# A change to a kernel

A Trainium2 kernel in raw Bass. Each change is traced through the code before it is run; then its result is given, and at the end why.

## The inputs

From the reference program:

~~~python
D_MODEL = 1024
BATCH = 1
SEQ = 2048
DEPTH = 1
DEC_BATCH = 8
DEC_SEQ = 1
PAST_LEN = 16384
PAGE_SIZE = 128
HEAD_DIM = 128
RET_HEADS = 4
RET_W = RET_HEADS * HEAD_DIM
MLA_HEADS = 4
MLA_NOPE = 128
MLA_ROPE = 64
MLA_V = 128
MLA_W = MLA_HEADS * MLA_V
Q_LORA = 384
KV_LORA = 256
MEM_HEADS = 4
MEM_W = MEM_HEADS * HEAD_DIM
N_MEM = 256
D_MIX = RET_W + MLA_W + MEM_W
RET_CHUNK = 128
Q_BLOCK = 128
ROPE_BASE = 10000.0
EPS = 1e-6
MLA_SCALE = (MLA_NOPE + MLA_ROPE) ** -0.5
MEM_SCALE = HEAD_DIM ** -0.5
IN_SIZES = (RET_W, RET_W, RET_W, Q_LORA, KV_LORA, MLA_ROPE, MEM_W, D_MIX)
D_IN = RET_W * 3 + Q_LORA + KV_LORA + MLA_ROPE + MEM_W + D_MIX
kernel_name = 'hybrid_retention_mla_memory_step'
_drawn_inputs = setup_inputs
def setup_inputs(seed: int = 0) -> dict:
    key = jax.random.key(seed)
    ks = jax.random.split(key, 24)
    f32 = jnp.float32
    N_PAGES = PAST_LEN // PAGE_SIZE
    n_used = DEC_BATCH * N_PAGES
    N_PHYS = n_used + n_used // 4
    nrm = lambda k, shape, scale: jax.random.normal(k, shape, f32) * scale
    gain = lambda k, shape: 1.0 + 0.02 * jax.random.normal(k, shape, f32)
    perm = jax.random.permutation(ks[6], N_PHYS)
    page_table = perm[:n_used].reshape(DEC_BATCH, N_PAGES).astype(jnp.int32)
    return {
        'x_prompt': nrm(ks[0], (BATCH, SEQ, D_MODEL), 1.0),
        'x_sample': nrm(ks[1], (DEC_BATCH, DEC_SEQ, D_MODEL), 1.0),
        'mem_prompt': nrm(ks[2], (BATCH, N_MEM, D_MODEL), 1.0),
        'cache_ckv': nrm(ks[3], (DEPTH, N_PHYS, PAGE_SIZE, KV_LORA), 1.0),
        'cache_kpe': nrm(ks[4], (DEPTH, N_PHYS, PAGE_SIZE, MLA_ROPE), 1.0),
        'page_table': page_table,
        'state_ret': nrm(ks[5], (DEPTH, DEC_BATCH, RET_HEADS, HEAD_DIM, HEAD_DIM), 0.1),
        'cache_mem_k': nrm(ks[7], (DEPTH, DEC_BATCH, N_MEM, MEM_HEADS, HEAD_DIM), 1.0),
        'cache_mem_v': nrm(ks[8], (DEPTH, DEC_BATCH, N_MEM, MEM_HEADS, HEAD_DIM), 1.0),
        'norm_g': gain(ks[9], (DEPTH, D_MODEL)),
        'w_in': nrm(ks[10], (DEPTH, D_MODEL, D_IN), D_MODEL ** -0.5),
        'ret_gn_g': gain(ks[11], (DEPTH, RET_W)),
        'mla_qnorm_g': gain(ks[12], (DEPTH, Q_LORA)),
        'w_uq': nrm(ks[13], (DEPTH, Q_LORA, MLA_HEADS, MLA_NOPE + MLA_ROPE), Q_LORA ** -0.5),
        'w_uk': nrm(ks[14], (DEPTH, KV_LORA, MLA_HEADS, MLA_NOPE), KV_LORA ** -0.5),
        'mla_kvnorm_g': gain(ks[15], (DEPTH, KV_LORA)),
        'w_uv': nrm(ks[16], (DEPTH, KV_LORA, MLA_HEADS, MLA_V), KV_LORA ** -0.5),
        'mem_norm_g': gain(ks[17], (DEPTH, D_MODEL)),
        'w_mem_kv': nrm(ks[18], (DEPTH, D_MODEL, 2 * MEM_W), D_MODEL ** -0.5),
        'w_out': nrm(ks[19], (DEPTH, D_MIX, D_MODEL), D_MIX ** -0.5),
        'final_norm_g': gain(ks[20], (D_MODEL,)),
    }
def setup_inputs(seed=0):
    import zlib
    import numpy as np
    out = dict(_drawn_inputs(seed))
    spreads = {}
    factors = {'cache_ckv': 8.0,
     'cache_kpe': 8.0,
     'ret_gn_g': 71.991,
     'mla_qnorm_g': 8.0,
     'mla_kvnorm_g': 8.994,
     'mem_norm_g': 23.714,
     'final_norm_g': 25.174,
     'cache_mem_k': 7.934,
     'cache_mem_v': 6.682}
    for name, (base, spread) in spreads.items():
        noise = np.random.default_rng([zlib.crc32(name.encode()), seed]).standard_normal(out[name].shape)
        drawn = base * np.exp(spread * noise) if base else spread * noise
        out[name] = __import__('jax').numpy.asarray(drawn.astype(out[name].dtype))
    for name, factor in factors.items():
        out[name] = (out[name] * factor).astype(out[name].dtype)
    return out
~~~

## The kernel

This version passes the check below. Parts that the changes do not touch are left out, as marked.

~~~python
from contextlib import ExitStack
import numpy as np
import concourse.bass as bass
from concourse import mybir
F32 = mybir.dt.float32
F32R = mybir.dt.float32r
I32 = mybir.dt.int32
ALU = mybir.AluOpType
ACT = mybir.ActivationFunctionType
AX_X = mybir.AxisListType.X
RMAX = bass.bass_isa.ReduceOp.max
P = 128
D = 1024
# ... lines 14 to 17 left out
HEADS = 4
# ... lines 19 to 28 left out
KD = D // P
BLOCKS = SEQ // P
# ... lines 31 to 36 left out
        self.at = base
    def up(self, n=1):
        self.at = self.at + n
        return self.at
class Room:
    def __init__(self, nc, ctx, tag):
        self.nc, self.ctx, self.tag, self.sems = nc, ctx, tag, []
# ... lines 44 to 48 left out
    def sem(self, name):
        self.sems.append(self.nc.alloc_semaphore(f"{self.tag}_{name}"))
        return self.sems[-1]
# ... lines 52 to 73 left out
SW = 2 * P
QUAD = 4
# ... lines 76 to 81 left out
EARLY = MEM_TILES + KEY_TILES
HALF = KD // 2
# ... lines 84 to 108 left out
def project(nc, t):
    with ExitStack() as ctx:
# ... lines 111 to 113 left out
        raw = r.sb("raw", [P, 2, KD, SW])
        wh = [r.sb("wh0", [P, KD, SW], F32R)]
        wl = [r.sb("wl0", [P, KD, SW], F32R)]
# ... lines 117 to 122 left out
        with ExitStack() as early:
            def first(name, shape, dt=F32):
                return early.enter_context(nc.sbuf_tensor(f"pn_{name}", shape, dt))
# ... lines 126 to 149 left out
        w_in = [r.sem(f"w_in{j}") for j in range(2)]
# ... lines 151 to 163 left out
        with nc.Block() as block:
# ... lines 165 to 182 left out
            def _(sp):
# ... lines 184 to 198 left out
                sp.dma_start(gain[:, :], t["mem_norm_g"].to_broadcast([P, D])).then_inc(gain_in, 16)
# ... lines 200 to 203 left out
                sp.dma_start(gain[:, :], t["norm_g"].to_broadcast([P, D])).then_inc(gain_in, 16)
# ... lines 205 to 259 left out
            def stage_free(eng, n):
                at = (n - EARLY) // 2
                if at >= 2:
                    eng.wait_ge(st_out[at % 2], 16 * (at // 2))
# ... lines 264 to 271 left out
            def _(act):
# ... lines 273 to 278 left out
                def high_part(b):
                    for half in range(1 if b == SAMPLE else 2):
# ... lines 281 to 283 left out
                        if b == SAMPLE:
                            act.copy(xsT[:, :, :].rearrange("p k b -> p (k b)"), ps_t[:, h % 2, 0, 0:KD * DEC]).then_inc(xs_ok, 1)
                        elif b < 2:
                            act.copy(xmT[:, chunk, b * P:(b + 1) * P], ps_t[:, h % 2, :, :]).then_inc(xm_ok, 1)
                        else:
                            act.copy(xh[:, chunk, (b - 2) * P:(b - 1) * P], ps_t[:, h % 2, :, :]).then_inc(hi_ok, 1)
                def early_tile(n):
                    act.wait_ge(mm_ok, n + 1)
                    to, w = early_target(n)
                    act.copy(to, ps[:, n % QUAD, 0:w]).then_inc(ev_act, 1)
                def split(s):
                    w = STRIPES[s][2]
                    act.wait_ge(w_in[s % 2], 16 * (MEM_STRIPES // 2 + s // 2 + 1))
# ... lines 297 to 301 left out
                    act.copy(wh[s % 2][:, :, 0:w], raw[:, s % 2, :, 0:w]).then_inc(w_hi, 1)
# ... lines 303 to 349 left out
            def _(dve):
# ... lines 351 to 361 left out
                def scale(q, u):
                    w = of_pair(q)[0]
                    at = x[0:w, (2 * q + u) % 4, :]
                    dve.scalar_tensor_tensor(at, at, stat[0:w, q % 2, 1, u:u + 1], gain[0:w, :], ALU.mult, ALU.mult).then_inc(xn_ok, 1)
# ... lines 366 to 369 left out
                def low_part(b):
                    for half in range(2):
                        h = 2 * (b - 2) + half
                        at = slice(half * HALF, (half + 1) * HALF), slice((b - 2) * P, (b - 1) * P)
                        dve.wait_ge(hi_ok, h + 1)
                        dve.tensor_tensor(xl[:, at[0], at[1]], ps_t[:, h % 2, :, :], xh[:, at[0], at[1]], ALU.subtract).then_inc(lo_ok, 1)
# ... lines 376 to 379 left out
                def split(s):
                    w = STRIPES[s][2]
                    dve.wait_ge(w_hi, s + 1)
                    dve.tensor_tensor(wl[s % 2][:, :, 0:w], raw[:, s % 2, :, 0:w], wh[s % 2][:, :, 0:w], ALU.subtract).then_inc(w_lo, 1)
                def rotate(n):
# ... lines 385 to 395 left out
                    for a in range(2):
                        last = dve.tensor_tensor(by_sin[:, :, a * half:(a + 1) * half], z[:, :, 1 - a, :],
# ... lines 398 to 456 left out
            def _(pe):
                def turn(b):
                    pe.wait_ge(xn_ok, b + 1)
                    for half in range(1 if b == SAMPLE else 2):
# ... lines 461 to 463 left out
                        elif h >= 6:
                            pe.wait_ge(lo_ok, h - 5)
# ... lines 466 to 469 left out
                        else:
                            for k in range(HALF):
                                at = (half * HALF + k) * P
# ... lines 473 to 477 left out
                def memory_tile(n):
# ... lines 479 to 481 left out
                    pe.wait_ge(w_in[m % 2], 16 * (m // 2 + 1))
# ... lines 483 to 509 left out
                def sample_rows(s, u):
                    w = STRIPES[s][2]
                    if u == rows_at(s)[0]:
# ... lines 513 to 517 left out
                        for k in range(KD):
                            at = k % QUAD * 32
# ... lines 520 to 540 left out
                for u in range(BLOCKS):
                    pe.wait_ge(lo_ok, 2 * (u + 1))
# ... lines 543 to 555 left out
        self.sem = sem
    def start(self, eng):
        eng.sem_inc(self.sem, 2)
    def of(self, b, ago=0):
# ... lines 560 to 568 left out
def prepare_plan():
    tiles = [("turn", 0, k) for k in TURNS_OF[0:2]]
# ... lines 571 to 574 left out
                tiles = tiles + [("turn", 0, k) for k in TURNS_OF[2:]]
            if i + 1 < BATCHES and 0 <= m - TURN_AFTER < len(TURNS_OF):
                tiles.append(("turn", i + 1, TURNS_OF[m - TURN_AFTER]))
    act, dve, at = Count(), Count(), Count(-1)
# ... lines 579 to 590 left out
        elif k in ("pe0", "pe1"):
# ... lines 592 to 595 left out
        elif k in ("pe0s", "pe1s"):
# ... lines 597 to 606 left out
class Begin:
    def __init__(self, nc, ctx, early):
        def sb(to, name, shape, dt=F32R):
# ... lines 610 to 613 left out
        self.arrived = nc.alloc_semaphore("begin_arrived")
def prompt_latent_prepare(nc, t, begin):
    with ExitStack() as ctx:
# ... lines 617 to 646 left out
        (zk_in, rot0_in, gk_in, gq_in, ident_in, k_in, v_in, q_in, chain, sq_ok, ckv_ok, kp_ok, normed, mm_ok, act_ok, dve_ok, w_hi, w_lo, r_ok, kp_out) = [
            r.sem(n) for n in ("zk_in rot0_in gk_in gq_in ident_in k_in v_in q_in chain sq_ok ckv_ok kp_ok normed mm_ok act_ok dve_ok w_hi w_lo r_ok "
# ... lines 649 to 654 left out
        index = {x: g for g, x in enumerate(tiles)}
# ... lines 656 to 662 left out
        with nc.Block() as block:
# ... lines 664 to 700 left out
            def _(pool):
# ... lines 702 to 705 left out
                def load_turned(i):
                    if i >= 2:
                        pool.wait_ge(dve_ok, free[index["prod", i - 2, "pe1s"]][1])
# ... lines 709 to 738 left out
            def _(act):
# ... lines 740 to 747 left out
                def high_part(g):
# ... lines 749 to 753 left out
                    if k in ("pe0s", "pe1s"):
                        act.wait_ge(r_ok, 2 * i + int(k[2]) + 1)
                        act.copy(st[:, stage[g] % STAGES, 0, :], turned[:, :]).then_inc(act_ok, 1)
                        return
                    act.wait_ge(mm_ok, g + 1)
                    if k == "kp":
                        if i >= 2:
                            act.wait_ge(kp_out, 16 * (i - 1))
                        act.copy(kpT[:, i % 2, :], ps[:, g % BANKS, :]).then_inc(act_ok, 1)
                    elif what == "turn":
                        if i >= 2:
                            act.wait_ge(mm_ok, index["prod", i - 2, "pe1s"] + 1)
                        act.copy(xT[:, i % 2, 0, part(k), :], ps[:, g % BANKS, :]).then_inc(act_ok, 1)
                    else:
                        act.copy(st[:, stage[g] % STAGES, 0, :], ps[:, g % BANKS, :]).then_inc(act_ok, 1)
# ... lines 769 to 771 left out
                act.copy(w_k[:, 0, :, :], raw_k[:, :, :]).then_inc(w_hi, 1)
                act.wait_ge(v_in, 16)
                act.copy(w_v[:, 0, :, :], raw_v[:, :, :]).then_inc(w_hi, 1)
                for g, (what, i, k) in enumerate(tiles):
# ... lines 776 to 779 left out
                    if i == 0 and k == "cq2":
                        act.wait_ge(q_in, 16)
                        act.copy(w_n[:, 0, :, :, :], raw_q[:, :, :, 0:HD]).then_inc(w_hi, 1)
                    if what == "prod" and i == 0 and k == "v1":
# ... lines 784 to 786 left out
                        last.then_inc(w_hi, 1)
            @block.vector
            def _(dve):
# ... lines 790 to 802 left out
                def norm(i, n):
                    j = i % 2
                    if n == 0:
                        if i >= 1:
                            dve.wait_ge(mm_ok, index["turn", i - 1, "cq2"] + 1)
# ... lines 808 to 810 left out
                        for x in range(BATCH4):
                            last = dve.scalar_tensor_tensor(ckvn[:, j, x, :], zc[:, j, x, QL:QL + KVL], stat[:, 1, 1, x:x + 1],
                                                            gains[:, QL:], ALU.mult, ALU.mult)
                        last.then_inc(ckv_ok, 1)
                    elif n == 1:
# ... lines 816 to 822 left out
                        dve.tensor_tensor(k_parts[:, :, 1, :], kpe[:, j, :, :], k_parts[:, :, 0, :], ALU.subtract).then_inc(kp_ok, 1)
                    else:
                        dve.wait_ge(gq_in, 16)
                        for x in range((n - 2) * 2, (n - 1) * 2):
                            last = dve.scalar_tensor_tensor(cqn[:, x, :], zc[:, j, x, 0:QL], stat[:, 1, 0, x:x + 1], gains[:, 0:QL],
# ... lines 828 to 830 left out
                def weights(n):
                    dve.wait_ge(w_hi, n + 1)
                    if n == 0:
                        dve.tensor_tensor(w_k[:, 1, :, :], raw_k[:, :, :], w_k[:, 0, :, :], ALU.subtract).then_inc(w_lo, 1)
                    elif n == 1:
                        dve.tensor_tensor(w_v[:, 1, :, :], raw_v[:, :, :], w_v[:, 0, :, :], ALU.subtract).then_inc(w_lo, 1)
                    elif n == 2:
                        dve.tensor_tensor(w_n[:, 1, :, :, :], raw_q[:, :, :, 0:HD], w_n[:, 0, :, :, :], ALU.subtract).then_inc(w_lo, 1)
                    else:
                        dve.tensor_tensor(w_p[:, 1, 0, :, :, :], raw_q[:, :, :, HD:], w_p[:, 0, 0, :, :, :], ALU.subtract)
                        for _, here, there in halves:
                            last = dve.tensor_tensor(w_p[:, 1, 1, :, :, here], raw_q[:, :, :, HD + there.start:HD + there.stop],
                                                     w_p[:, 0, 1, :, :, here], ALU.subtract)
                        last.then_inc(w_lo, 1)
                def low_part(g):
# ... lines 846 to 854 left out
                    if k in ("pe0s", "pe1s"):
# ... lines 856 to 861 left out
                        dve.tensor_tensor(st[:, o, 1, :], turned[:, :], st[:, o, 0, :], ALU.subtract).then_inc(dve_ok, 1)
                        return
                    dve.wait_ge(act_ok, high[g])
                    if what == "turn":
                        dve.tensor_tensor(xT[:, i % 2, 1, part(k), :], bank, xT[:, i % 2, 0, part(k), :], ALU.subtract).then_inc(dve_ok, 1)
                    else:
                        o = stage[g] % STAGES
                        dve.tensor_tensor(st[:, o, 1, :], bank, st[:, o, 0, :], ALU.subtract).then_inc(dve_ok, 1)
# ... lines 870 to 891 left out
            def _(pe):
                THREE = ((0, 0), (1, 0), (0, 1))
                def turn(g):
# ... lines 895 to 911 left out
                def product(g):
                    _, i, k = tiles[g]
                    j = i % 2
                    if k == "k0":
                        pe.wait_ge(dve_ok, low[index["turn", i, "ckv1"]])
# ... lines 917 to 919 left out
                    if k == "q0":
                        pe.wait_ge(dve_ok, low[index["turn", i, "cq2"]])
# ... lines 922 to 928 left out
                    steps = [(c, a, b) for c in chunks for a, b in THREE]
                    for c, a, b in steps:
                        first, last = (c, a, b) == steps[0], (c, a, b) == steps[-1]
                        if k[0] == "k":
                            mm = pe.matmul(out, w_k[:, a, c, head], xT[:, j, b, 3 + c, :], start=first, stop=last)
                        elif k[0] == "v":
                            mm = pe.matmul(out, xT[:, j, b, 3 + c, head], w_v[:, a, c, :], start=first, stop=last)
                        elif k[0] == "q":
# ... lines 937 to 941 left out
                for g, (what, i, k) in enumerate(tiles):
# ... lines 943 to 945 left out
                    if what == "turn":
                        turn(g)
# ... lines 948 to 950 left out
AHEAD = 2
ROWS = AHEAD + 1
RING = 4
PAIR = 2 * P
PAIRS_Q = BLOCKS // 2
class Ahead:
    def __init__(self, nc, ctx):
        def sb(name, shape, dt=F32R):
            return ctx.enter_context(nc.sbuf_tensor(f"ahead_{name}", shape, dt))
        self.raw = [sb(f"raw{c}", [P, 2, D], F32) for c in range(3)]
        self.wh, self.wl = [sb(n, [P, 2, D]) for n in ("wh", "wl")]
        self.cat, self.gate = [sb(n, [P, JC, P], F32) for n in ("cat", "gate")]
        self.ch, self.cl = [sb(n, [P, JC, P]) for n in ("ch", "cl")]
# ... lines 964 to 970 stand in the diff
    with ExitStack() as ctx:
        r = Room(nc, ctx, "la")
        r.sems.append(begin.arrived)
        def of_head(name, b, j):
            return (early if b == 0 else ctx).enter_context(nc.sbuf_tensor(f"la_{name}{b}_{j}", [P, 2, WIDE], F32R))
# ... lines 976 to 979 left out
        ahead = Ahead(nc, last)
        assert AHEAD_COLS == 4 * 2 * SEQ
        for name, of in (("keys", keys), ("query", query), ("q_rot", q_rot), ("value", value)):
# ... lines 983 to 991 left out
        cat = r.sb("cat", [P, 2, PAIR])
        ps_s = r.ps("ps_s", [P, 3, 512])
        ps_p = r.ps("ps_p", [P, RING, 512])
        ps_o = r.ps("ps_o", [P, 512])
        consts, chain, s_ps, s_ok, bias_ok, exp_ok, row_ok, pT_ps, ph_ok, pl_ok, pv_ps, cat_ok = [r.sem(n) for n in (
            "consts chain s_ps s_ok bias_ok exp_ok row_ok pT_ps ph_ok pl_ok pv_ps cat_ok").split()]
# ... lines 998 to 1004 stand in the diff
            return [(c, min(CHUNK, n - c)) for c in range(0, n, CHUNK)]
        first_chunk, first_group = [[0, 0]], [0]
        for u in range(len(units)):
            mid = first_chunk[u][0] + len(chunks(u, 0))
            first_chunk[u][1] = mid
            first_chunk.append([mid + len(chunks(u, 1)), 0])
            first_group.append(first_group[-1] + units[u][1] + 1)
        steps = [(u, g) for u, (_, p) in enumerate(units) for g in range(0, p + 1, 2)]
        def width(u, g):
            return 2 * PAIR - P if g == units[u][1] else 2 * PAIR
        def groups(u, g):
            return range(g, min(g + 2, units[u][1] + 1))
        def score_items(u):
            return [("score", u, (q, n)) for q in range(2) for n in range(len(chunks(u, q)))] if u < len(units) else []
        def with_ends(items, nexts):
            for n, (what, u, (q, c)) in enumerate(items):
                yield (what, u, (q, c))
                if c == len(chunks(u, q)) - 1:
                    yield ("exp", u, q)
                if n % 2 == 1 and nexts:
                    yield nexts.pop(0)
            yield from nexts
        def order():
            for u in range(AHEAD):
                yield from with_ends(score_items(u), [])
            for q in range(2):
                yield ("norm", 0, q)
            yield ("turn",) + steps[0]
# ... lines 1033 to 1051 stand in the diff
                sp.dma_start(causal[:, :], t["c_causal"]).then_inc(consts, 16)
                for u, (h, p) in enumerate(units):
                    sp.wait_ge(cat_ok, u + 1)
                    sp.dma_start(t["s_cat"][2 * p:2 * p + 2, :, W3 + h * P:W3 + (h + 1) * P].rearrange("x p q -> p x q"),
                                 cat[:, u % 2, :].rearrange("p (x q) -> p x q", x=2)).then_inc(cat_out[u % 2], 16)
                    if u == LAST:
                        sp.wait_ge(pv_ps, first_group[LAST])
                        for c in range(3):
                            sp.dma_start(ahead.raw[c][:, :, :], w_rows[:, 2 * c:2 * c + 2, :]).then_inc(ahead.w_in[c], 16)
                        sp.dma_start(gate0, t["s_zt"][W3:, 0:P].rearrange("(j p) q -> p j q", p=P)).then_inc(ahead.gate_in, 16)
# ... lines 1062 to 1069 stand in the diff
                    b = h % 2
                    if h >= 2:
                        pool.wait_ge(pv_ps, first_group[(h - 1) * PAIRS_Q])
                    for j in range(BATCHES):
                        cols = slice(j * WIDE, (j + 1) * WIDE)
# ... lines 1075 to 1085 left out
            def _(dve):
                link = linker(dve, chain)
                def score(u, q, n):
                    s, at = u % ROWS, first_chunk[u][q]
# ... lines 1090 to 1092 left out
                    dve.wait_ge(s_ps, at + n + 1)
                    m = causal[:, 8 * P - w * P:] if n == len(chunks(u, q)) - 1 else causal[:, 0:w * P]
                    dve.tensor_tensor_reduce(out=row[:, s, q, c * P:(c + w) * P], in0=ps_s[:, (at + n) % 3, 0:w * P],
# ... lines 1096 to 1102 left out
                def normalise(u, q):
                    s = u % ROWS
                    n = (2 * units[u][1] + q + 1) * P
# ... lines 1106 to 1108 left out
                def low_part(u, g):
# ... lines 1110 to 1112 left out
                    dve.tensor_tensor(pl[:, n % RING, 0:w], ps_p[:, n % RING, 0:w], ph[:, n % RING, 0:w], ALU.subtract).then_inc(pl_ok, 1)
                dve.wait_ge(consts, 16)
                for what, u, n in order():
                    if what == "score":
                        score(u, *n)
                    elif what == "exp":
# ... lines 1119 to 1139 stand in the diff
                def exp(u, q):
                    s = u % ROWS
                    n = (2 * units[u][1] + q + 1) * P
                    act.wait_ge(bias_ok, 2 * u + q + 1)
                    act.activation(row[:, s, q, 0:n], row[:, s, q, 0:n], ACT.Exp, bias=soft[:, s, q, 1:2], scale=MLA_SCALE,
                                   accum_out=soft[:, s, q, 2:3]).then_inc(exp_ok, 1)
                def high_part(u, g):
                    n = first_group[u] + g
                    w = width(u, g)
                    act.wait_ge(pT_ps, n + 1)
                    if n >= RING:
                        act.wait_ge(pv_ps, n - RING + 1)
                    act.copy(ph[:, n % RING, 0:w], ps_p[:, n % RING, 0:w]).then_inc(ph_ok, 1)
# ... lines 1153 to 1170 stand in the diff
                            act.wait_ge(cat_out[u % 2], 16 * (u // 2))
                        act.copy(cat[:, u % 2, :], ps_o[:, 0:PAIR]).then_inc(cat_ok, 1)
            @block.tensor
            def _(pe):
                arrived = set()
                def score(u, q, n):
                    h, p = units[u]
# ... lines 1178 to 1191 left out
                    at = first_chunk[u][q] + n
                    if at >= 3:
                        pe.wait_ge(s_ok, at - 2)
                    out, of = ps_s[:, at % 3, 0:w * P], slice(0, w * P)
# ... lines 1196 to 1201 left out
                def turn(u, g):
                    h, p = units[u]
# ... lines 1204 to 1208 left out
                    at = 0
                    for x in range(2):
                        for q in range(1 if x == 1 and g == p else 0, 2):
                            of = row[:, u % ROWS, q, (2 * g + x) * P:(2 * g + x + 1) * P]
                            mm = pe.transpose(ps_p[:, n % RING, at:at + P], of, ident[:, :])
                            at = at + P
                    mm.then_inc(pT_ps, 1)
                def values(u, g):
                    h, p = units[u]
# ... lines 1218 to 1246 left out
def merge(nc, t, ahead, ident):
    with ExitStack() as ctx:
        r = Room(nc, ctx, "mg")
        r.sems.extend(ahead.sems)
        wh = r.sb("wh", [P, JC - 2, D], F32R)
        wl = r.sb("wl", [P, JC - 2, D], F32R)
# ... lines 1253 to 1255 left out
        cat = [ahead.cat, r.sb("cat1", [P, JC, P])]
        gate = [ahead.gate, r.sb("gate1", [P, JC, P])]
        silu = r.sb("silu", [P, JC, P])
        gated = r.sb("gated", [P, JC, P])
        ch = [ahead.ch, r.sb("ch1", [P, JC, P], F32R)]
        cl = [ahead.cl, r.sb("cl1", [P, JC, P], F32R)]
        h = r.sb("h", [P, D])
        stat = r.sb("stat", [P, 4])
        s_cat = r.sb("s_cat", [P, JC, DEC])
        s_silu = r.sb("s_silu", [P, JC, DEC])
        s_stat = r.sb("s_stat", [DEC, 4])
        ps = r.ps("ps", [P, 2, D])
        ps_g = r.ps("ps_g", [P, JC, DEC])
        ps_s = r.ps("ps_s", [P, 512])
        ps_f = r.ps("ps_f", [DEC, D])
        (consts, w_ok, chain, s_in, s_gate_ps, s_silu_ok, s_gated_ok, s_clear, s_mm, s_rows_ok, s_ps, s_chain, s_y_ok,
         s_out) = [r.sem(n) for n in ("consts w_ok chain s_in s_gate_ps s_silu_ok s_gated_ok s_clear s_mm s_rows_ok s_ps "
                                      "s_chain s_y_ok s_out").split()]
        w_in = ahead.w_in + [r.sem(f"w_in{c}") for c in range(3, JC // 2)]
# ... lines 1275 to 1277 left out
        w_hi = r.sem("w_hi")
        silu_ok, gated_ok, hi_ok, lo_ok, y_ps, h_ok, y_ok = [
            Mark(r.sem(n)) for n in "silu_ok gated_ok hi_ok lo_ok y_ps h_ok y_ok".split()]
        flat = "p j q -> p (j q)"
        y, x = ahead.raw[1], ahead.raw[2]
        raw = [ahead.raw[0][:, :, :], y[:, :, :], x[:, :, :], wraw[:, 0, :, :], wraw[:, 1, :, :], ahead.raw[0][:, :, :]]
        s_x, s_y, s_rows = wraw[0:DEC, 0, 0, :], wraw[0:DEC, 0, 1, :], wraw[:, 1, 0, 0:512]
        s_gate = cat[1][0:DEC, :, :].rearrange(flat)
# ... lines 1286 to 1288 left out
        SAMPLE_AT = {4: (0, 1), 6: (2,), 8: (3,), 10: (4,), JC: (5,)}
        with nc.Block() as block:
            @block.sync
            def _(sp):
# ... lines 1293 to 1297 left out
                def load(b, i, j):
                    sp.wait_ge(gated_ok.sem, gated_ok.of(b, 2))
                    sp.dma_start(gate[j][:, :, :], t["s_zt"][W3:, bass.ds(b * P, P)].rearrange("(j p) q -> p j q", p=P))\
                      .then_inc(b_in[j], 16)
                    sp.dma_start(cat[j][:, :, :].rearrange(flat), t["s_cat"][bass.ds(b, 1), :, :].rearrange("a p n -> (a p) n"))\
# ... lines 1303 to 1306 left out
                def store(b, i, j):
                    sp.wait_ge(y_ok.sem, y_ok.of(b))
                    sp.dma_start(y_rows[bass.ds(b * P, P), :], y[:, j, :]).then_inc(y_out[j], 16)
                for c in (3, 4):
                    sp.dma_start(raw[c], w_rows[:, 2 * c:2 * c + 2, :]).then_inc(w_in[c], 16)
# ... lines 1312 to 1319 stand in the diff
                sp.wait_ge(s_mm, 3)
                load_x(0, 0)
                load_x(1, 1)
                sp.wait_ge(w_ok, 3)
                sp.wait_ge(s_mm, 4)
# ... lines 1325 to 1337 left out
            def views(j):
                return [a.rearrange(flat) for a in (cat[j][:, :, :], gate[j][:, :, :], silu[:, :, :], gated[:, :, :],
                                                    ch[j][:, :, :], cl[j][:, :, :])]
            @block.vector
            def _(dve):
                for m in (gated_ok, lo_ok, h_ok, y_ok):
                    m.start(dve)
                STEPS = 2 + 11
                def features(b, i, j):
                    c, g, e, gt, hi, lo = views(j)
                    dve.wait_ge(silu_ok.sem, silu_ok.of(b))
                    dve.wait_ge(lo_ok.sem, lo_ok.of(b, 1))
                    dve.tensor_tensor(gt, c, e, ALU.mult).then_inc(gated_ok.sem, 1)
                    dve.wait_ge(hi_ok.sem, hi_ok.of(b))
                    dve.tensor_tensor(lo, gt, hi, ALU.subtract).then_inc(lo_ok.sem, 1)
                def low_weights(c):
                    dve.wait_ge(w_hi, c)
                    dve.tensor_tensor(wl[:, 2 * c - 2:2 * c, :], raw[c], wh[:, 2 * c - 2:2 * c, :], ALU.subtract).then_inc(w_ok, 1)
                def norm(link, w, of, to, st):
                    link(dve.tensor_tensor_reduce(out=to, in0=of, in1=of, scale=1.0, scalar=0.0, op0=ALU.mult, op1=ALU.add,
                                                  accum_out=st[0:w, 0:1]))
                    link(dve.tensor_scalar(st[0:w, 1:2], st[0:w, 0:1], 1.0 / D, EPS, ALU.mult, ALU.add))
# ... lines 1360 to 1371 left out
                    dve.wait_ge(y_out[j], (i + 1) * 16)
                    norm(link, P, h[:, :], y[:, j, :], stat).then_inc(y_ok.sem, 1)
                def sample_rows():
                    link = linker(dve, s_chain)
                    dve.wait_ge(s_ps, 1)
# ... lines 1377 to 1383 stand in the diff
                    low_weights(c)
                    if c == 1:
                        dve.wait_ge(s_in, 32)
                        dve.wait_ge(s_silu_ok, 1)
                        dve.tensor_tensor(s_silu[:, :, :], s_cat[:, :, :], s_silu[:, :, :], ALU.mult).then_inc(s_gated_ok, 1)
                dve.wait_ge(consts, 48)
                dve.wait_ge(w_ok, JC // 2 - 1)
                dve.wait_ge(s_mm, JC // 2)
# ... lines 1392 to 1401 left out
            def _(act):
                for m in (silu_ok, hi_ok):
                    m.start(act)
                def body(b, i, j):
                    c, g, e, gt, hi, lo = views(j)
                    act.wait_ge(b_in[j], (i + 1) * 32)
                    act.wait_ge(gated_ok.sem, gated_ok.of(b, 1))
                    act.activation(e, g, ACT.Silu).then_inc(silu_ok.sem, 1)
# ... lines 1410 to 1416 stand in the diff
                    act.wait_ge(w_in[c], 16)
                    act.copy(wh[:, 2 * c - 2:2 * c, :], raw[c]).then_inc(w_hi, 1)
                    if c == 1:
                        act.wait_ge(s_gate_ps, 1)
                        act.activation(s_silu[:, :, :], ps_g[:, :, :], ACT.Silu).then_inc(s_silu_ok, 1)
                body(1, 0, 1)
                act.wait_ge(s_mm, JC // 2)
                act.wait_ge(w_ok, 4)
                act.copy(s_rows, ps_s[:, :]).then_inc(s_rows_ok, 1)
# ... lines 1426 to 1429 left out
            def _(pe):
                y_ps.start(pe)
                def sample_gate():
                    pe.wait_ge(s_in, 32)
                    for c in range(JC):
                        mm = pe.transpose(ps_g[:, c, :], s_gate[:, c * P:(c + 1) * P], ident[0:DEC, 0:DEC])
                    mm.then_inc(s_gate_ps, 1)
                def sample(pair):
                    pe.wait_ge(w_in[pair], 16)
# ... lines 1439 to 1441 left out
                    for x in range(2):
                        for n in range(2):
                            part = (2 * x + n) * QR
                            mm = pe.matmul(ps_s[part:part + DEC, :], s_silu[:, 2 * pair + x, :], raw[pair][:, x, n * 512:(n + 1) * 512],
                                           start=(pair == 0), stop=(pair == JC // 2 - 1))
                    mm.then_inc(s_mm, 1)
                def body(b, i, j, first=False):
                    pe.wait_ge(lo_ok.sem, lo_ok.of(b))
                    pe.wait_ge(h_ok.sem, h_ok.of(b, 2))
                    for c in range(JC):
                        if first and c % 2 == 0:
                            if c == 2:
# ... lines 1454 to 1460 stand in the diff
                                mm = pe.matmul(ps[:, j, n * 512:(n + 1) * 512], a[:, c, :], wt[:, n * 512:(n + 1) * 512],
                                               start=(c == 0 and a is ch[j] and wt is high), stop=(c == JC - 1 and a is cl[j]))
                    mm.then_inc(y_ps.sem, 1)
                    if first:
                        for pair in SAMPLE_AT[JC]:
# ... lines 1466 to 1476 left out
GP = 16
# ... lines 1478 to 1484 left out
SETS = DEC // QUADS
# ... lines 1486 to 1492 left out
def gather(pool, t, index, g, nat, kp, sem):
    where = bass.IndirectOffsetOnAxis(ap=index[:, g:g + 1], axis=0)
# ... lines 1495 to 1498 left out
def sample_attention_and_retention(nc, t, keep):
    with ExitStack() as ctx:
        r = Room(nc, ctx, "sa")
        index, q32, ident, pull, low = keep.index, keep.q32, keep.ident, keep.pull, keep.low
        fold = r.sb("fold", [P, SETS, DEC * HEADS])
        acc = r.sb("acc", [P, SETS, VW])
        r.sems.append(keep.rows_in)
# ... lines 1506 to 1518 left out
        weight = r.sb("weight", [P, SETS])
# ... lines 1520 to 1574 left out
        with nc.Block() as block:
# ... lines 1576 to 1629 left out
            def _(dve):
# ... lines 1631 to 1634 left out
                def turn(g, n):
# ... lines 1636 to 1682 left out
                def new_state(b):
                    dve.wait_ge(out_ps, b + 1)
                    dve.wait_ge(st_ps, b + 1)
                    for h in range(HEADS):
                        last = dve.scalar_tensor_tensor(state[:, h, :], state[:, h, :], S_DEC[h], bank_b[:, h, :], ALU.mult, ALU.add)
# ... lines 1688 to 1729 left out
                dve.tensor_tensor(below[:, :, :], lowest[:, :].unsqueeze(1).to_broadcast([SETS, QUADS, QR]),
                                  lowT.rearrange("u (j n) -> u j n", j=QUADS), ALU.subtract).then_inc(fin_dve, 1)
# ... lines 1732 to 1744 left out
            def _(act):
                def exp(g):
# ... lines 1747 to 1761 left out
                def queries(b):
# ... lines 1763 to 1765 left out
                    act.copy(qT[:, :, :], bank_a[:, :, :]).then_inc(qT_ok, 1)
                def keys(b):
# ... lines 1768 to 1770 left out
                    act.copy(kT[:, :, :], bank_b[:, :, :]).then_inc(kT_ok, 1)
# ... lines 1772 to 1792 left out
                def memory_out(b):
# ... lines 1794 to 1796 left out
                    act.copy(cat_m[:, :, :], bank_a[:, :, :]).then_inc(cat_m_ok, 1)
# ... lines 1798 to 1985 left out
class Keep:
    def __init__(self, nc, ctx):
        def sb(name, shape, dt=F32):
            return ctx.enter_context(nc.sbuf_tensor(f"keep_{name}", shape, dt))
        self.index = sb("index", [P, STEPS], I32)
# ... lines 1991 to 1996 left out
        self.rows_in = nc.alloc_semaphore("keep_rows_in")
def sample_prepare(nc, t, keep):
    with ExitStack() as ctx:
        r = Room(nc, ctx, "sp")
        index, q32, ident, low0 = keep.index, keep.q32, keep.ident, keep.low[:, 0, :]
# ... lines 2002 to 2053 left out
        steps = r.sb("steps", [GP, P])
# ... lines 2055 to 2066 left out
        with nc.Block() as block:
# ... lines 2068 to 2128 left out
            def _(dve):
                link = linker(dve, chain)
                def rotate(x, h, d, c, s, out_view):
                    half = d // 2
                    for a in range(2):
                        lo, hi = slice(a * half, (a + 1) * half), slice((1 - a) * half, (2 - a) * half)
                        dve.tensor_tensor(cos[:, 0:h, lo], x[:, :, lo], c[:, lo].unsqueeze(1).to_broadcast([DEC, h, half]), ALU.mult)
                        last = dve.tensor_tensor(sin[:, 0:h, lo], x[:, :, hi], s[:, lo].unsqueeze(1).to_broadcast([DEC, h, half]),
# ... lines 2137 to 2139 left out
                def new_state(b):
                    dve.wait_ge(outer_ps, b + 1)
                    for h in range(HEADS):
                        last = dve.scalar_tensor_tensor(state[:, b, h, :], state[:, b, h, :], G[h],
# ... lines 2144 to 2187 left out
                for s in range(3):
                    last = dve.tensor_tensor(prod[:, s, :, :], q4[:, s, :, :],
# ... lines 2190 to 2465 left out
def build(nc, arrays):
# ... lines 2467 to 2474 left out
    with ExitStack() as ctx, ExitStack() as last, ExitStack() as early:
        begin = Begin(nc, ctx, early)
        prompt_latent_prepare(nc, t, begin)
        ahead = prompt_latent_attention(nc, t, begin, early, last)
# ... lines 2479 to 2488 left out
~~~

## The check

Each version is built for the chip and then run in the instruction-level simulator with its race detector on. The run must end, and the outputs must be finite and agree with the reference within bounds. A version can fail by a data race, a semaphore race, a deadlock, NaN or inf, wrong values, a read of memory that it has not written, or a refusal by the build. The simulator fills memory that was never written with NaN and refuses most reads of bytes that still belong to an earlier tile.

## Change 1, to the kernel above

~~~diff
--- before.py
+++ after.py
@@ -964,7 +964,8 @@
         self.w_in = [nc.alloc_semaphore(f"ahead_w_in{c}") for c in range(3)]
         self.gate_in, self.cat_in, self.w_hi, self.w_ok, self.silu_ok, self.gated_ok, self.hi_ok, self.lo_ok = [
             nc.alloc_semaphore(f"ahead_{n}") for n in "gate_in cat_in w_hi w_ok silu_ok gated_ok hi_ok lo_ok".split()]
-        self.sems = self.w_in + [self.gate_in, self.cat_in, self.w_hi, self.w_ok, self.silu_ok, self.gated_ok, self.hi_ok, self.lo_ok]
+        self.cat_out = [nc.alloc_semaphore(f"ahead_cat_out{j}") for j in range(2)]
+        self.sems = self.w_in + self.cat_out + [self.gate_in, self.cat_in, self.w_hi, self.w_ok, self.silu_ok, self.gated_ok, self.hi_ok, self.lo_ok]
 JC = MIX // P
 AHEAD_COLS = 5 * 2 * D + 4 * MIX
 def prompt_latent_attention(nc, t, begin, early, last):
@@ -998,7 +999,7 @@
         kp_in = [r.sem(f"kp_in{j}") for j in range(BATCHES)]
         in_ = [[r.sem(f"in{b}_{j}") for j in range(BATCHES)] for b in range(2)]
         v_in = [[r.sem(f"v_in{b}_{j}") for j in range(BATCHES)] for b in range(2)]
-        cat_out = [r.sem(f"cat_out{j}") for j in range(2)]
+        cat_out = ahead.cat_out
         units = [(h, p) for h in range(HEADS) for p in range(PAIRS_Q)]
         def chunks(u, q):
             n = 2 * units[u][1] + q + 1
@@ -1033,19 +1034,33 @@
             for k, (u, g) in enumerate(steps):
                 last = k + 1 == len(steps) or steps[k + 1][0] != u
                 nexts = [("norm", u + 1, q) for q in range(2)] if g == 0 and u + 1 < len(units) else []
+                turns = [("turn",) + steps[k + 1]] if k + 1 < len(steps) else []
                 if g == 0 and last:
                     yield from nexts
-                    nexts = []
-                if k + 1 < len(steps):
-                    yield ("turn",) + steps[k + 1]
-                if g == 0:
-                    yield from with_ends(score_items(u + AHEAD), nexts)
+                    items = list(with_ends(score_items(u + AHEAD), []))
+                    at = items.index(("exp", u + AHEAD, 0))
+                    yield from items[:at] + turns + items[at:]
+                else:
+                    yield from turns
+                    if g == 0:
+                        yield from with_ends(score_items(u + AHEAD), nexts)
                 yield ("values", u, g)
                 if last:
                     yield ("cat", u, 0)
         LAST = (HEADS - 1) * PAIRS_Q
         w_rows = t["w_out"].rearrange("a (j p) n -> p (a j) n", p=P)
         gate0 = ahead.gate[:, :, :]
+        U = len(units)
+        W_HIGH = [(U - 5, 0), (U - 5, 2), (U - 4, 0), (U - 4, 2)]
+        W_LOW = [(U - 5, 2), (U - 4, 0), (U - 4, 2), (U - 4, 4)]
+        SILU = [(U - 3, 4), (U - 2, 0), (U - 2, 2)]
+        GATED = [(U - 2, 0), (U - 2, 2), (U - 2, 4)]
+        CAT_HIGH = [(U - 2, 4), (U - 2, 6), (U - 1, 0)]
+        CAT_LOW = [(U - 2, 6), (U - 1, 0), (U - 1, 2)]
+        def weight(of, x):
+            return of[:, x // 2, x % 2 * (D // 2):(x % 2 + 1) * (D // 2)]
+        def third(of, x):
+            return of[:, x * (JC // 3):(x + 1) * (JC // 3), :]
         with nc.Block() as block:
             @block.sync
             def _(sp):
@@ -1062,8 +1077,6 @@
                     if u == LAST + 1:
                         sp.wait_ge(cat_out[LAST % 2], 16 * (LAST // 2 + 1))
                         sp.dma_start(ahead.cat[:, :, :].rearrange("p j q -> p (j q)"), t["s_cat"][0, :, :]).then_inc(ahead.cat_in, 16)
-                for j in range(2):
-                    sp.wait_ge(cat_out[j], 16 * len(units) // 2)
             @block.gpsimd
             def _(pool):
                 for h in range(HEADS):
@@ -1119,21 +1132,25 @@
                         bias(u, n)
                     elif what == "norm":
                         normalise(u, n)
-                        if (u, n) == (len(units) - 4, 1):
-                            dve.wait_ge(ahead.w_hi, 1)
-                            dve.tensor_tensor(ahead.wl[:, :, :], ahead.raw[0][:, :, :], ahead.wh[:, :, :], ALU.subtract)\
-                               .then_inc(ahead.w_ok, 1)
-                        elif (u, n) == (len(units) - 1, 1):
-                            dve.wait_ge(ahead.cat_in, 16)
-                            dve.wait_ge(ahead.silu_ok, 1)
-                            dve.tensor_tensor(ahead.cat[:, :, :], ahead.cat[:, :, :], gate0, ALU.mult).then_inc(ahead.gated_ok, 1)
                     elif what == "turn":
                         for g in groups(u, n):
                             low_part(u, g)
-                        if (u, n) == (len(units) - 1, 4):
-                            dve.wait_ge(ahead.hi_ok, 1)
-                            dve.wait_ge(ahead.gated_ok, 1)
-                            dve.tensor_tensor(ahead.cl[:, :, :], ahead.cat[:, :, :], ahead.ch[:, :, :], ALU.subtract)\
+                        if (u, n) in W_LOW:
+                            x = W_LOW.index((u, n))
+                            dve.wait_ge(ahead.w_hi, x + 1)
+                            dve.tensor_tensor(weight(ahead.wl, x), weight(ahead.raw[0], x), weight(ahead.wh, x), ALU.subtract)\
+                               .then_inc(ahead.w_ok, 1)
+                        if (u, n) in GATED:
+                            x = GATED.index((u, n))
+                            dve.wait_ge(ahead.cat_in, 16)
+                            dve.wait_ge(ahead.silu_ok, x + 1)
+                            dve.tensor_tensor(third(ahead.cat, x), third(ahead.cat, x), third(ahead.gate, x), ALU.mult)\
+                               .then_inc(ahead.gated_ok, 1)
+                        if (u, n) in CAT_LOW:
+                            x = CAT_LOW.index((u, n))
+                            dve.wait_ge(ahead.hi_ok, x + 1)
+                            dve.wait_ge(ahead.gated_ok, x + 1)
+                            dve.tensor_tensor(third(ahead.cl, x), third(ahead.cat, x), third(ahead.ch, x), ALU.subtract)\
                                .then_inc(ahead.lo_ok, 1)
             @block.scalar
             def _(act):
@@ -1153,18 +1170,21 @@
                 for what, u, n in order():
                     if what == "exp":
                         exp(u, n)
-                        if (u, n) == (len(units) - 1, 1):
-                            act.wait_ge(ahead.gate_in, 16)
-                            act.activation(gate0, gate0, ACT.Silu).then_inc(ahead.silu_ok, 1)
                     elif what == "turn":
                         for g in groups(u, n):
                             high_part(u, g)
-                        if (u, n) == (len(units) - 5, 2):
+                        if (u, n) in W_HIGH:
+                            x = W_HIGH.index((u, n))
                             act.wait_ge(ahead.w_in[0], 16)
-                            act.copy(ahead.wh[:, :, :], ahead.raw[0][:, :, :]).then_inc(ahead.w_hi, 1)
-                        elif (u, n) == (len(units) - 1, 2):
-                            act.wait_ge(ahead.gated_ok, 1)
-                            act.copy(ahead.ch[:, :, :], ahead.cat[:, :, :]).then_inc(ahead.hi_ok, 1)
+                            act.copy(weight(ahead.wh, x), weight(ahead.raw[0], x)).then_inc(ahead.w_hi, 1)
+                        if (u, n) in SILU:
+                            x = SILU.index((u, n))
+                            act.wait_ge(ahead.gate_in, 16)
+                            act.activation(third(ahead.gate, x), third(ahead.gate, x), ACT.Silu).then_inc(ahead.silu_ok, 1)
+                        if (u, n) in CAT_HIGH:
+                            x = CAT_HIGH.index((u, n))
+                            act.wait_ge(ahead.gated_ok, x + 1)
+                            act.copy(third(ahead.ch, x), third(ahead.cat, x)).then_inc(ahead.hi_ok, 1)
                     elif what == "cat":
                         act.wait_ge(pv_ps, first_group[u + 1])
                         if u >= 2:
@@ -1312,8 +1332,10 @@
                 sp.dma_start(parts[:, :, :].rearrange("p n b -> p (n b)"), t["c_parts"][:, 0:2 * DEC]).then_inc(consts, 16)
                 sp.dma_start(gain[:, :], t["final_norm_g"].unsqueeze(0).to_broadcast([P, D])).then_inc(consts, 16)
                 sp.wait_ge(s_gate_ps, 1)
+                for j in range(2):
+                    sp.wait_ge(ahead.cat_out[j], 16 * HEADS * PAIRS_Q // 2)
                 load(1, 0, 1)
-                sp.wait_ge(ahead.w_ok, 1)
+                sp.wait_ge(ahead.w_ok, 4)
                 sp.wait_ge(s_mm, 1)
                 sp.dma_start(raw[5], w_rows[:, 10:12, :]).then_inc(w_in[5], 16)
                 sp.wait_ge(w_ok, 2)
@@ -1377,7 +1399,7 @@
                     link(dve.tensor_tensor(s_x, ps_f[:, :], s_x, ALU.add))
                     norm(link, DEC, s_x, s_y, s_stat).then_inc(s_y_ok, 1)
                 dve.memset(ps_s[:, :], 0.0).then_inc(s_clear, 1)
-                dve.wait_ge(ahead.lo_ok, 1)
+                dve.wait_ge(ahead.lo_ok, 3)
                 dve.sem_inc(gated_ok.sem, 1)
                 dve.sem_inc(lo_ok.sem, 1)
                 for c in range(1, JC // 2):
@@ -1410,7 +1432,7 @@
                     act.wait_ge(gated_ok.sem, gated_ok.of(b))
                     act.wait_ge(y_ps.sem, y_ps.of(b, 2))
                     act.copy(hi, gt).then_inc(hi_ok.sem, 1)
-                act.wait_ge(ahead.hi_ok, 1)
+                act.wait_ge(ahead.hi_ok, 3)
                 act.sem_inc(silu_ok.sem, 1)
                 act.sem_inc(hi_ok.sem, 1)
                 for c in range(1, JC // 2):
@@ -1454,7 +1476,7 @@
                                 sample_gate()
                             for pair in SAMPLE_AT.get(c, ()):
                                 sample(pair)
-                            pe.wait_ge(ahead.w_ok if c == 0 else w_ok, max(c // 2, 1))
+                            pe.wait_ge(*((ahead.w_ok, 4) if c == 0 else (w_ok, c // 2)))
                         high, low = (ahead.wh[:, c, :], ahead.wl[:, c, :]) if c < 2 else (wh[:, c - 2, :], wl[:, c - 2, :])
                         for a, wt in ((ch[j], high), (ch[j], low), (cl[j], high)):
                             for n in range(2):
~~~

### Trace

1. The hunks, in order.
- `Ahead`: adds two semaphores `ahead.cat_out`, also put in `self.sems`.
- Attention semaphores: `cat_out` becomes an alias of `ahead.cat_out`.
- `order()`: for a unit with a single step, the next "turn" moves behind the q=0 scores of unit u+2 and in front of `("exp", u+2, 0)`. Six placement lists and the slicers `weight` and `third` are added.
- Attention sync queue: the final wait for both `cat_out` at 256 is removed.
- Attention vector: one weight subtract, one gate product and one low part become 4, 3 and 3 pieces. The touched buffers are `ahead.wl/raw[0]/wh/cat/gate/ch/cl`.
- Attention scalar: the same split for `wh`, the Silu and `ch`.
- Merge sync queue: gains the two `cat_out` waits before `load(1, 0, 1)`, and `ahead.w_ok` goes from 1 to 4.
- Merge vector, scalar and tensor: `lo_ok` 3, `hi_ok` 3, and `(ahead.w_ok, 4)` at c = 0.

2. Shapes and lists. SEQ = 2048 gives BLOCKS = 16, PAIRS_Q = 8 and 32 units, with p = u % 8. `steps` uses `range(0, p + 1, 2)`. Unit 27 (p=3) has g = 0, 2; units 28 and 29 have 0, 2, 4; units 30 and 31 have 0, 2, 4, 6. Does each list entry occur, or is a piece silently skipped? W_HIGH is (27,0), (27,2), (28,0), (28,2). W_LOW is (27,2), (28,0), (28,2), (28,4). SILU is (29,4), (30,0), (30,2). GATED is (30,0), (30,2), (30,4). CAT_HIGH is (30,4), (30,6), (31,0). CAT_LOW is (30,6), (31,0), (31,2). Every pair is a step, and each is yielded once as a turn.

3. Coverage of the slices. `weight` gives (row 0, 0:512), (row 0, 512:1024), then the same for row 1, which covers [P, 2, 1024]. JC = 1536/128 = 12, so `third` gives 0:4, 4:8, 8:12. Nothing of `wh`, `wl`, `ch` or `cl` stays unwritten.

4. Can `items.index(("exp", u + AHEAD, 0))` fail when there is no such unit? The branch needs g = 0 and last, which means p = 0 or p = 1. The largest such u is 25, so the target is at most 27. `with_ends` yields that tuple after the last q=0 chunk. No exception arises.

5. Does moving the turn create a cycle? Take u = 0. The order is now norm(1,0), norm(1,1), score(2,0,·), turn(1,0), exp(2,0), score(2,1,·), exp(2,1), values(0,0), cat(0). The turn needs rows of unit 1, and both norms are already in front. PE waits `s_ok, at - 2` while scoring; the vector queue takes those scores before `low_part`. The scalar queue reaches `high_part(1, 0)` before `exp(2, 0)`, whose bias comes later on the vector queue. Vector, scalar and PE walk one order, and each wait among them points backwards or to the same item.

6. Ring of `ps_p`/`ph`. `high_part` waits `pv_ps, n - RING + 1`. For u with p = 1, the turn of u+1 has groups up to n = first_group[u] + 3, which needs pv_ps of first_group[u]. The values of unit u-1 come earlier. For p = 0, n is one smaller. The ring does not close on itself. Scores, exps and norms keep their mutual order, so `first_chunk`, `bias_ok` and `exp_ok` counts hold. Row slot (u+2)%3 belonged to u-1, whose turns are all earlier than the scores.

7. New weight pieces. The sync queue loads `raw[0]` after `cat_ok` 25 and `pv_ps, first_group[LAST]`, u = 24. Scalar at (27,0) waits `w_in[0], 16`, then copies and raises w_hi to 1. Vector at (27,2) waits w_hi 1; at (28,0) 2; at (28,2) 3; at (28,4) 4. The matching copies sit one step earlier each time. cat(24) is long past at turn(27,0), so the load can be issued.

8. Gate and cat pieces. Scalar Silu at (29,4), (30,0), (30,2) gives silu_ok 1, 2, 3. Vector products at (30,0), (30,2), (30,4) wait for 1, 2, 3 and for `cat_in`, whose load is issued at u = 25 after cat_out[0] = 16·13 = 208. Scalar high copies at (30,4), (30,6), (31,0) wait gated_ok 1, 2, 3. Vector lows at (30,6), (31,0), (31,2) wait hi_ok 1, 2, 3 and also their own gated_ok. The Trainium skill's VectorE page warns that the drain does not make a same-engine read-after-write safe; that gated_ok wait covers it. Each semaphore has one incrementing engine, so a count identifies its piece. All operands are SBUF with equal shapes.

9. The merge counts. `raw[5]` overwrites `ahead.raw[0]` after `ahead.w_ok, 4` and `s_mm, 1`. Count 4 implies all four subtracts, and through w_hi all four copies. PE at c = 0 waits `ahead.w_ok` 4; at c = 2, `w_ok` 1, equal to the old `max(c // 2, 1)`. `lo_ok` 3 comes before the vector engine credits its marks, and `hi_ok` 3 before the scalar engine credits its own. Block 0 of cat and gate is not reloaded before the `gated_ok` mark.

10. The removed wait. Unit 30 and 31 stores can still be in flight at the end of attention. Is DRAM `s_cat` read too soon? The sync queue waits each `cat_out` to 16·4·8//2 = 256 before `load(1, 0, 1)`. Each semaphore gets 16 stores of 16 = 256, so the wait is reachable and means all landed. Block 0 was already read behind 208. Later loads follow on the same queue.

11. Are the semaphores cleared under flying stores? They left attention's Room and entered `ahead.sems`, which merge's Room takes by `r.sems.extend(ahead.sems)`. The waits to 256 precede merge's exit.

12. The SBUF source `cat` of attention (2 KiB) is released while the last stores may still read it. Which merge tensor lies there, and is it written before the 256 waits? Counting past Ahead, attention places a head set of 64 KiB, `row` 48 KiB and `ph`/`pl` 16 KiB, with further constants, before `cat`. That puts `cat` at 128 KiB or more if they are laid in that order. Merge's `wh`, `wl`, the x/raw pair, gain, `cat1`, `gate1`, `silu` and `gated` take about 124 KiB, then `ch1`, `cl1`, `h`, then small `s_cat`. `ch1` and `cl1` are written only after `b_in[1]`, whose load follows the 256 waits. `h` follows PE's pass over all weights, which needs `raw[5]`, also issued behind them. Only the small `s_cat`/`s_silu` tail or early-loaded constants could be exposed. The allocation lines and any end-of-block drain are left out, so this overlap cannot be shown.

13. Weighing. Ordering, counts and coverage all close. The riskiest new access is the reuse of attention's `cat` bytes and the read of `t["s_cat"]` in merge while stores fly. The DRAM part is closed by `sp.wait_ge(ahead.cat_out[j], 16 * HEADS * PAIRS_Q // 2)`; the SBUF part is closed for the large neighbours by the same line, with a residue in unprinted placement. The forecast is a pass, with a data race the alternative.

Verdict before the run: it passes the check (chance of passing: 74 in 100).

### Result

The version passed the check. It also gave the right result on a Trainium2 chip.

## Why change 1 passed

A near version read memory that it had not written, or went out of bounds:

~~~text
RuntimeError: Attempt to read data for sbuf tensor ahead_wh (id: 189) accessed memory that's potentially conflicting with
  - la_query0_1 (line 976, 
~~~

From that version to this one:

~~~diff
--- before.py
+++ after.py
@@ -1052,7 +1052,7 @@
         gate0 = ahead.gate[:, :, :]
         U = len(units)
-        W_HIGH = [(U - 5, 2), (U - 5, 4), (U - 4, 0), (U - 4, 2)]
-        W_LOW = [(U - 5, 4), (U - 4, 0), (U - 4, 2), (U - 4, 4)]
-        SILU = [(U - 3, 2), (U - 3, 4), (U - 2, 0)]
+        W_HIGH = [(U - 5, 0), (U - 5, 2), (U - 4, 0), (U - 4, 2)]
+        W_LOW = [(U - 5, 2), (U - 4, 0), (U - 4, 2), (U - 4, 4)]
+        SILU = [(U - 3, 4), (U - 2, 0), (U - 2, 2)]
         GATED = [(U - 2, 0), (U - 2, 2), (U - 2, 4)]
         CAT_HIGH = [(U - 2, 4), (U - 2, 6), (U - 1, 0)]
~~~

The fragile place is the pairing of the placement lists with `order()`. A piece runs only if its `(u, n)` is really yielded as a turn, since the code merely tests `in W_HIGH` or `in W_LOW`. `range(0, p + 1, 2)` gives unit U - 5 = 27 (p = 3) only g = 0 and 2. The passing lists, `W_HIGH = [(U - 5, 0), (U - 5, 2), (U - 4, 0), (U - 4, 2)]` and `W_LOW` starting at `(U - 5, 2)`, hold only real steps, so `w_hi` rises 1, 2, 3, 4 in piece order.

The near version listed `(U - 5, 4)`, which no step yields. Scalar skipped piece 1, and vector skipped low piece 0. The copies of pieces 0 and 2 still raised `w_hi` to 2, so at (28, 0) vector passed `dve.wait_ge(ahead.w_hi, x + 1)` with x = 1. It then read `weight(ahead.wh, 1)`, which nobody had written and which still belonged to an attention tensor. The message names `ahead_wh` and `la_query0_1`; it is cut before the reader, so that instruction is likely. A later wait for `w_hi` 4 could not have been met either, as only three copies exist (not run).

The rule, that most reads of bytes still belonging to an earlier tile are refused, comes from the check. The step count comes from the code.

The trace in hindsight. Step 2 decided it: it listed the g values of units 27 to 31 and asked whether a piece could be "silently skipped", exactly the near version's fault. Steps 3 and 7 finished it with slice coverage and the `w_hi` counts 1 to 4. Step 13 called the reuse of attention's `cat` bytes and the read of `t["s_cat"]` the riskiest access, while the near run failed at the lists; the passing run has the `cat_out` waits moved, but no run printed here isolates that move. Step 12 rests on left-out allocations and a guessed order of tensors, with the size of `wraw` unprinted. The simulator pass shows no conflict found there for this build, and the chip gave the right result; neither shows which line protects those bytes.

To carry over. When work is split into pieces placed by membership of a step list, check that every listed pair is yielded by the loop that makes the steps. A skipped piece can leave a counting wait satisfied by a later piece.
